# A change to a kernel

A Trainium2 kernel in Tile. Each change is traced through the code before it is run; then its result is given, and at the end why.

## The inputs

From the reference program:

~~~python
D_MODEL = 1024
BATCH = 1
SEQ = 256
DEPTH = 2
HEAD_DIM = 64
RET_HEADS = 4
FOX_HEADS = 4
RWKV_HEADS = 4
RET_W = RET_HEADS * HEAD_DIM
FOX_W = FOX_HEADS * HEAD_DIM
RWKV_W = RWKV_HEADS * HEAD_DIM
RET_CHUNK = 128
FOX_BLOCK = 128
ROPE_BASE = 10000.0
DECAY_LORA = 64
AAA_LORA = 64
GATE_LORA = 128
N_BRANCH = 3
D_FF = -(-(8 * D_MODEL) // (3 * 256)) * 256
NORM_EPS = 1e-6
RET_GN_EPS = 1e-5
RWKV_GN_EPS = 64e-5
RET_COLS = 4 * RET_W
FOX_COLS = 3 * FOX_W + FOX_HEADS
RWKV_COLS = 3 * RWKV_W + DECAY_LORA + AAA_LORA + GATE_LORA
GATE_COLS = N_BRANCH * D_MODEL
IN_COLS = RET_COLS + FOX_COLS + RWKV_COLS + GATE_COLS
kernel_name = "hybrid_retention_fox_rwkv7_gated_block"
_drawn_inputs = setup_inputs
def setup_inputs(seed: int = 0) -> dict:
    key = jax.random.key(seed)
    ks = jax.random.split(key, 32)
    f32 = jnp.float32
    nrm = lambda k, shape, s: (jax.random.normal(k, shape, f32) * s)
    L, D = DEPTH, D_MODEL
    return {
        "x": nrm(ks[0], (BATCH, SEQ, D), 1.0),
        "mix_norm": 1.0 + nrm(ks[1], (L, D), 0.02),
        "w_in": nrm(ks[2], (L, D, IN_COLS), D ** -0.5),
        "ret_gn": 1.0 + nrm(ks[3], (L, RET_W), 0.02),
        "fox_q_norm": 1.0 + nrm(ks[4], (L, HEAD_DIM), 0.02),
        "fox_k_norm": 1.0 + nrm(ks[5], (L, HEAD_DIM), 0.02),
        "fox_f_bias": 2.0 + nrm(ks[6], (L, FOX_HEADS), 0.5),
        "rwkv_mu": jax.random.uniform(ks[7], (L, RWKV_COLS), f32),
        "rwkv_w0": nrm(ks[8], (L, RWKV_W), 0.5),
        "rwkv_w2": nrm(ks[9], (L, DECAY_LORA, RWKV_W), 0.1),
        "rwkv_a0": nrm(ks[10], (L, RWKV_W), 0.1),
        "rwkv_a2": nrm(ks[11], (L, AAA_LORA, RWKV_W), 0.1),
        "rwkv_g2": nrm(ks[12], (L, GATE_LORA, RWKV_W), GATE_LORA ** -0.5),
        "rwkv_k_k": 0.85 + nrm(ks[13], (L, RWKV_W), 0.02),
        "rwkv_k_a": 1.0 + nrm(ks[14], (L, RWKV_W), 0.02),
        "rwkv_r_k": nrm(ks[15], (L, RWKV_W), 0.1),
        "rwkv_gn": 1.0 + nrm(ks[16], (L, RWKV_W), 0.02),
        "p_ret": nrm(ks[17], (L, RET_W, D), RET_W ** -0.5),
        "p_fox": nrm(ks[18], (L, FOX_W, D), FOX_W ** -0.5),
        "p_rwkv": nrm(ks[19], (L, RWKV_W, D), RWKV_W ** -0.5),
        "w_out": nrm(ks[20], (L, D, D), D ** -0.5),
        "ffn_norm": 1.0 + nrm(ks[21], (L, D), 0.02),
        "w_gate_up": nrm(ks[22], (L, D, 2 * D_FF), D ** -0.5),
        "w_down": nrm(ks[23], (L, D_FF, D), D_FF ** -0.5),
    }
def setup_inputs(seed=0):
    import zlib
    import numpy as np
    out = dict(_drawn_inputs(seed))
    spreads = {}
    factors = {'ret_gn': 6.434,
     'fox_q_norm': 8.0,
     'fox_k_norm': 8.0,
     'rwkv_k_k': 64.0,
     'rwkv_k_a': 5.611,
     'rwkv_gn': 6.255,
     'ffn_norm': 4.565}
    for name, (base, spread) in spreads.items():
        noise = np.random.default_rng([zlib.crc32(name.encode()), seed]).standard_normal(out[name].shape)
        drawn = base * np.exp(spread * noise) if base else spread * noise
        out[name] = __import__('jax').numpy.asarray(drawn.astype(out[name].dtype))
    for name, factor in factors.items():
        out[name] = (out[name] * factor).astype(out[name].dtype)
    return out
~~~

## The kernel

This version passes the check below. Parts that the changes do not touch are left out, as marked.

~~~python
from contextlib import ExitStack, nullcontext
import numpy as np
import concourse.bass as bass
import concourse.tile as tile
from concourse import mybir
F32 = mybir.dt.float32
F32R = mybir.dt.float32r
I32 = mybir.dt.int32
BF16 = mybir.dt.bfloat16
AF = mybir.ActivationFunctionType
ALU = mybir.AluOpType
AX = mybir.AxisListType
P = 128
T = 256
DM = 1024
KT = DM // P
DEPTH = 2
HD = 64
DFF = 2816
FT = DFF // P
C = 64
NC = T // C
B = 32
Q = 16
NEG = 1e30
HALF_EXP = -0.5 * float(np.exp(-0.5))
AHEAD = 3
SM = 4
PINS = set()
GUESS = 0x5F08D980
PACE = {'lg': 3, 'pm': 0, 'fox6': 0.0, 'rwkv25': 0.0, 'hp_piece': 4.0, 'hp_gemm': 0.0, 'hp_rwkv': 0.0, 'hp_fox': 0.0, 'hp_ret': 0.0, 'hp_merge': 44.0, 'hp_turn': 0.0, 'gemms0': 3.04, 'gemms1': 3.31, 'gemms2': 5.65, 'gemms3': 3.34, 'gemms4': 32.96, 'gemms5': 10.98, 'rwkv0': 10.21, 'rwkv1': 11.2, 'rwkv2': 8.93, 'rwkv3': 1.29, 'rwkv4': 4.68, 'rwkv5': 0.99, 'rwkv6': 10.9, 'rwkv7': 6.78, 'rwkv8': 3.67, 'rwkv9': 15.39, 'rwkv10': 0.0, 'rwkv11': 0.1, 'rwkv12': 0.0, 'rwkv13': 4.53, 'rwkv14': 10.11, 'rwkv15': 3.46, 'rwkv16': 46.63, 'rwkv17': 6.78, 'rwkv18': 7.88, 'rwkv19': 1.76, 'fox0': 6.98, 'fox2': 4.26, 'fox3': 4.47, 'fox4': 9.38, 'ret0': 2.57, 'ret1': 2.4, 'ret2': 16.22, 'rwkv24': 0.61, 'rwkv22': 8.91, 'rwkv23': 25.79, 'rwkv20': 4.99, 'fox5': 10.77, 'ret4': 6.18, 'ret3': 0.0}
# ... lines 32 to 59 left out
CONSTS = _consts()
C_SHAPE = {"tri": (2, T), "retmask": (4, T), "tinit": (8, Q), "smask": (2, T)}
FETCHED = ("retmask", "cos", "sin", "tinit", "smask")
C_ORDER = [k for k in CONSTS if k not in FETCHED] + list(FETCHED)
C_OFF = {}
_o = 0
for _k in C_ORDER:
    C_OFF[_k] = (_o, CONSTS[_k].shape[1])
    _o += CONSTS[_k].shape[1]
    if _k == C_ORDER[-len(FETCHED) - 1]:
        C_RES = _o
C_TOT = _o
PARAMS = [("mixg", 8), ("ffng", 8), ("mu", 8), ("w0", 2), ("a0", 2), ("kk", 2), ("ka", 2), ("rk", 2),
          ("rgn", 2), ("retgn", 2), ("fq", 1), ("fk", 1), ("fb", 4), ("w2a2", 256), ("g2", 256)]
P_OFF = {}
# ... lines 75 to 78 left out
P_TOT = _o
P_RES = P_OFF["w2a2"][0]
N_IN = 7
def pack_inputs(inp, depth=DEPTH):
    f = {k: np.asarray(v) for k, v in inp.items()}
    out = {}
    def fm(a, n):
        return a.reshape(n, P).T
    out["xt"] = np.ascontiguousarray(f["x"][0].T.reshape(KT, P, T).transpose(1, 0, 2))
    out["const"] = np.concatenate([CONSTS[k] for k in C_ORDER], 1)
    pr = []
    for l in range(depth):
        fb = np.broadcast_to(f["fox_f_bias"][l][None, :], (P, 4))
        cols = {
# ... lines 93 to 96 left out
            "fq": np.tile(f["fox_q_norm"][l], 2)[:, None], "fk": np.tile(f["fox_k_norm"][l], 2)[:, None],
            "fb": fb, "w2a2": np.concatenate([f["rwkv_w2"][l], f["rwkv_a2"][l]], 0), "g2": f["rwkv_g2"][l],
        }
        pr.append(np.concatenate([cols[k] for k, _ in PARAMS], 1))
    out["par"] = np.ascontiguousarray(np.stack(pr))
    def tiles(w, cols, nk):
        return w[:, cols].reshape(nk, P, -1, P).transpose(1, 2, 0, 3)
    R, F, W, G = 0, 1024, 1024 + 772, 1024 + 772 + 1024
# ... lines 105 to 139 left out
class Kernel:
    def __init__(self, ctx, tc, d, depth=DEPTH, debug=None):
# ... lines 142 to 145 left out
        self.cp = e(tc.tile_pool(name="cp", bufs=1))
        self.raw = e(tc.tile_pool(name="raw", bufs=3))
        self.spl = e(tc.tile_pool(name="spl", bufs=4))
        self.xp = e(tc.tile_pool(name="xp", bufs=4))
        self.ps = e(tc.tile_pool(name="ps", bufs=4, space=bass.MemoryType.PSUM))
        self.dr = e(tc.tile_pool(name="dr", bufs=1, space=bass.MemoryType.DRAM))
        self.uid, self.pend = 0, None
        zero = self.cp.tile([P, T], mybir.dt.bfloat16, name="zero")
        nc.vector.memset(zero, 0.0)
        pz = self.ps.tile([P, T], F32, tag="sm", bufs=SM, name="pz")
        for _ in range(20):
            self.mmul(pz, zero[:, 0:P], zero, start=True, stop=True)
        par = [self.cp.tile([P, P_RES], F32, name=f"par{l}") for l in range(depth)]
# ... lines 159 to 161 left out
        w = [self.raw.tile([P, 2080], F32, tag="raw", name=self.nm("raw")) for _ in range(3)]
        nc.sync.dma_start(w[0][:, 0:1024 + KT], d["x0"])
        self.first = self.halves(w[0][:, 512:1024])
        self.gain = w[0][:, 1024:1024 + KT], self.cp.tile([P, KT], F32, name="gain0")
# ... lines 166 to 171 left out
        self.par = par
        self.con = con = self.cp.tile([P, C_RES], F32, name="con")
# ... lines 174 to 182 left out
        self.sink = self.cp.tile([P, 1], F32, name="sink")
# ... lines 184 to 186 left out
    def halves(x):
        return x[:, 0:2 * T].rearrange("p (a t) -> p a t", a=2)
    def xtile(self, name):
        return self.xp.tile([P, 2, T], F32, tag="x", bufs=5, name=name)
    def pinned(self, ins):
        if self.pend in PINS:
            self.tc.keep_in_program_order(ins)
        self.pend = None
        return ins
    def mmul(self, *a, **k):
        return self.pinned(self.nc.tensor.matmul(*a, **k))
    def trans(self, *a, **k):
        return self.pinned(self.nc.tensor.transpose(*a, **k))
    def queue(self, ins, other):
        self.tc.add_manual_dep(ins.ins, other.ins.name, mybir.DependencyInfo(mybir.DependencyClass.NoSync, mybir.DependencyReason.DATA),
                               reason="order")
    def pad(self, pool, n):
        self.nc.gpsimd.memset(pool.tile([P, n], F32, tag="pad", bufs=1, name=self.nm("pad")), 0.0)
    def load_rest(self):
        self.nc.sync.dma_start(self.xt[3], self.d["xt"][:, 6:8, :])
        self.nc.sync.dma_start(self.con, self.d["const"][:, 0:C_RES])
        self.nc.sync.dma_start(self.par[0], self.d["par"][0, :, 0:P_RES])
        self.cast = self.nc.gpsimd.tensor_copy(self.identb, self.c["ident"])
        self.nc.gpsimd.tensor_copy(self.maskb, self.c["foxmask"])
        for l in range(1, self.depth):
            self.nc.sync.dma_start(self.par[l], self.d["par"][l, :, 0:P_RES])
        self.nc.sync.dma_start(self.xt[0], self.d["xt"][:, 0:2, :])
    def dc(self, k):
        o, n = C_OFF[k]
        v = self.d["const"][:, o:o + n]
        return v.rearrange("p (a b) -> p a b", a=C_SHAPE[k][0]) if k in C_SHAPE else v
    def prm(self, l, k, i=0, n=1):
        o, w = P_OFF[k]
        return self.par[l][:, o + i:o + i + n]
    def nm(self, s):
        self.uid += 1
        return f"{s}_{self.uid}"
# ... lines 224 to 253 left out
    def early(self, name):
        n = int(PACE[name])
        return self.tc.high_priority(n) if n > 0 else nullcontext()
    def piece(self):
        with self.early("hp_piece"):
            self._piece()
    def _piece(self):
        nc = self.nc
        if not self.raws:
            src, n, width, o = self.jobs.pop(0)
            if hasattr(src, "shape") and src.shape[-1] == n * width:
                raw = self.raw.tile([P, 2080], F32, tag="raw", name=self.nm("raw"))
# ... lines 266 to 273 left out
        hi = self.spl.tile([P, 1056], F32R, tag="whi", name=self.nm("whi"))
        lo = self.spl.tile([P, 1056], F32R, tag="wlo", name=self.nm("wlo"))
# ... lines 276 to 278 left out
    def block(self):
        return self.cur.pop(0)
    def refill(self, held=0):
        while len(self.ready) <= max(AHEAD - held, 0) and (self.jobs or self.raws):
            self.piece()
        self.cur = self.ready.pop(0)
        self.mid = max(1, 3 * len(self.cur) // 8)
    def mm3(self, out, w, x, first, last, late=False):
        nc = self.nc
        (wh, wl), (xh, xl) = w, x
        self.mmul(out, wh, xh, start=first, stop=False)
        if late:
            wh, wl, xh, xl = wl, wh, xl, xh
        self.mmul(out, wh, xl, start=False, stop=False)
        self.mmul(out, wl, xh, start=False, stop=last)
    def gemm_pair(self, xs, tag="mm", hook=None, at=None):
        ps = self.ps.tile([P, 2, T], F32, tag=tag, bufs=8 - SM if tag == "mm" else SM, name=self.nm("mm"))
# ... lines 296 to 306 left out
    def gemm_halves(self, xs, kcut=None, hook=None, tag="mm"):
        ps = [self.ps.tile([P, T], F32, tag=tag, bufs=8 - SM if tag == "mm" else SM, name=self.nm("mm")) for _ in range(2)]
# ... lines 309 to 320 left out
        for lo, hi in ((0, kcut), (kcut, n)):
# ... lines 322 to 327 left out
    def first_pairs(self, xs):
        ps = [self.ps.tile([P, 2, T], F32, tag=t, bufs=n, name=self.nm("mm")) for t, n in (("sm", SM), ("sm", SM), ("mm", 8 - SM), ("mm", 8 - SM))]
# ... lines 330 to 349 left out
    def gemm_quad(self, xs):
        ps = [self.ps.tile([P, 2, T], F32, tag="mm", bufs=8 - SM, name=self.nm("mm")) for _ in range(2)]
        for kk in range(KT // 2):
            for j in range(2):
                for m in range(2):
                    for k in range(2 * kk, 2 * kk + 2):
                        if not self.cur:
                            self.refill()
                        self.mm3(ps[j][:, m, :], self.block(), xs[k], k == m == 0, k == KT - 1 and m == 1)
        return ps
    @staticmethod
    def run(gen):
        while True:
            try:
                next(gen)
            except StopIteration as e:
                return e.value
    def rsqrt(self, ss, scale, eps, name, op=ALU.add):
        nc = self.nc
        shape = list(ss.shape)
        z, y, u = (self.xp.tile(shape, F32, tag=f"{t}_{name}", bufs=1, name=self.nm(t)) for t in "zyu")
# ... lines 371 to 383 left out
    def head_sums(self, sq, out):
        for t in range(2):
            for a in range(2):
                self.mmul(out[:, t, 2 * a:2 * a + 2], sq[:, a, t * P:(t + 1) * P], self.c["sel"], start=True, stop=True)
    def spread(self, y, out):
        nc = self.nc
        ex = self.t2.tile([P, 2, 4, HD], F32, tag="t2", name=self.nm("ex"))
        nc.scalar.copy(ex, y.unsqueeze(3).broadcast_to([P, 2, 4, HD]))
        for a in range(2):
            for t in range(2):
                self.trans(out[:, a, t * P:(t + 1) * P], ex[:, t, 2 * a:2 * a + 2, :].rearrange("p h d -> p (h d)"),
                                    self.c["ident"])
    def split(self, pool, src, shape, tags, engine=None):
        nc = self.nc
        hi = pool.tile(shape, F32R, tag=tags[0], name=self.nm("hi"))
        lo = pool.tile(shape, F32R, tag=tags[1], name=self.nm("lo"))
        hf = hi.bitcast(F32)
        nc.scalar.copy(hi, src)
        (engine or nc.vector).tensor_tensor(out=lo, in0=src, in1=hf, op=ALU.subtract)
        return hi, lo
    def norm_start(self, l, gname):
        self.nl, self.ng, self.xs, self.sums = l, gname, [], 0
        self.acc = self.xp.tile([P, 2, T], F32, tag="acc", bufs=1, name=self.nm("acc"))
    def norm_add(self, j, sums=True, first=False):
        nc = self.nc
        x = self.first if first else self.xt[j]
        hi = self.xp.tile([P, 2, T], F32R, tag="xh", name=self.nm("xh"))
        lo = self.xp.tile([P, 2, T], F32R, tag="xl", name=self.nm("xl"))
# ... lines 412 to 427 left out
    def norm_sum(self, j):
        nc = self.nc
        self.sums += 1
        if j == 0:
            first = self.nl == 0 and self.ng == "mixg"
            nc.scalar.activation(self.acc, self.first if first else self.xt[j], AF.Square)
        else:
            sq = self.xp.tile([P, 2, T], F32, tag="sq", bufs=1, name=self.nm("sq"))
            nc.scalar.activation(sq, self.xt[j], AF.Square)
            nc.vector.tensor_tensor(out=self.acc, in0=self.acc, in1=sq, op=ALU.add)
    def rstd(self):
# ... lines 439 to 442 left out
        tot = self.xp.tile([P, T], F32, tag="tot", bufs=1, name=self.nm("tot"))
        nc.vector.tensor_tensor(out=tot, in0=acc[:, 0, :], in1=acc[:, 1, :], op=ALU.add)
        pn = self.ps.tile([P, 2], F32, tag="sm", bufs=SM, name=self.nm("pn"))
# ... lines 446 to 449 left out
        self.dg = dg = self.xp.tile([P, T], F32, tag="tot", bufs=1, name=self.nm("dg"))
        for t in range(2):
            nc.vector.tensor_scalar(out=dg[:, t * P:(t + 1) * P], in0=self.c["ident"], scalar1=rn[:, t:t + 1], scalar2=None, op0=ALU.mult)
    def replicate(self):
        nc = self.nc
        pss = self.ps.tile([P, T], F32, tag="sm", bufs=SM, name=self.nm("pss"))
        self.mmul(pss, self.c["tri"][:, 0, P:], self.dg, start=True, stop=True)
        self.rs = self.xp.tile([P, T], F32, tag="rs", bufs=1, name=self.nm("rstd"))
        nc.scalar.copy(self.rs, pss)
    def mm3n(self, out, x, w, s, first, last):
        nc = self.nc
        (wh, wl), (xh, xl) = w, x
        self.mmul(out, xh[:, s], wh, start=first, stop=False)
        self.mmul(out, xh[:, s], wl, start=False, stop=False)
        self.mmul(out, xl[:, s], wh, start=False, stop=last)
    def gemm_n(self, width, xs, name="mv"):
        ps = [self.ps.tile([P, width], F32, tag="mm", bufs=8 - SM, name=self.nm(name)) for _ in range(2)]
        for k in range(KT):
            if not self.cur:
                self.refill()
            w = self.block()
            for t in range(2):
                self.mm3n(ps[t], xs[k], w, slice(t * P, (t + 1) * P), k == 0, k == KT - 1)
            if len(self.cur) == self.mid:
                yield
        return ps
    @staticmethod
    def parts(ps):
        return ((i, ps[i]) for i in range(2)) if isinstance(ps, list) else ((slice(0, 2), ps),)
    def bs(self, ap, o):
        return ap if isinstance(o, int) else self.b2(ap)
    def b2(self, ap):
        return ap.unsqueeze(1).broadcast_to([P, 2, T])
    def layer(self, l):
# ... lines 484 to 493 left out
        with ExitStack() as st:
            e = st.enter_context
            self.big = e(tc.tile_pool(name="big", bufs=1))
            self.pad(self.big, 24)
            self.t2 = e(tc.tile_pool(name="t2", bufs=13))
            self.sm = e(tc.tile_pool(name="sm", bufs=1))
# ... lines 500 to 527 left out
        def step(n):
            try:
                with self.early("hp_" + n):
                    clock[n] += next(run[n])
            except StopIteration:
                del run[n], clock[n]
            for m, g in self.start:
                run[m], clock[m] = g, clock["gemm"]
            self.start = []
# ... lines 537 to 541 left out
    def gemms(self, l, xs, rstd, rn):
# ... lines 543 to 545 left out
        for _ in self.fox_in(l, xs, rn, fx):
# ... lines 547 to 549 left out
        for _ in self.ret_in(l, xs, rstd, rn, rt):
# ... lines 551 to 554 left out
        def gate(b, c):
            ps = yield from self.gemm_pair(xs)
            g = gates[b, c] = self.big.tile([P, 2, T], F32, tag="gate", bufs=8, name=self.nm("gate"))
            nc.vector.tensor_tensor(out=g, in0=ps, in1=self.b2(rstd), op=ALU.mult)
            nc.scalar.activation(g, g, AF.Tanh, scale=0.5)
        def merge(bb, c):
            y = [(self.y[bb][0][:, k, :], self.y[bb][1][:, k, :]) for k in range(2)]
            ps = self.run(self.gemm_pair(y))
            g, m = gates[bb, c], gates[0, c]
            with self.early("hp_merge"):
                nc.vector.scalar_tensor_tensor(out=g, in0=g, scalar=1.0, in1=ps, op0=ALU.add, op1=ALU.mult)
                if bb:
                    nc.vector.tensor_tensor(out=m, in0=m, in1=g, op=ALU.add)
            if bb == 2:
                with self.early("hp_turn"):
                    hi, lo = self.split(self.t2, m, [P, 2, T], ("t2", "t2"))
                self.mx.extend((hi[:, i, :], lo[:, i, :]) for i in range(2))
# ... lines 572 to 591 left out
    def ffn(self, l):
        tc, nc, d = self.tc, self.nc, self.d
        xs = self.xs
        hs = []
        last = l + 1 == self.depth
        with ExitStack() as st:
            e = st.enter_context
            hp = e(tc.tile_pool(name="hp", bufs=1))
            self.pad(hp, 16)
            ft = e(tc.tile_pool(name="ft", bufs=3))
            for j in range(FT // 2):
# ... lines 603 to 610 left out
                t = ft.tile([P, 2, T], F32, tag="t", name=self.nm("t"))
# ... lines 612 to 616 left out
                h = ft.tile([P, 2, T], F32, tag="h", name=self.nm("h"))
# ... lines 618 to 623 left out
            for j in range(4):
                ps = self.gemm_halves(hs) if j == 3 else self.run(self.gemm_pair(hs))
                t = None if last else ft.tile([P, 2, T], F32, tag="t", name=self.nm("t"))
# ... lines 627 to 637 left out
    def t512(self, name, dt=F32):
        return self.t2.tile([P, 2, T], dt, tag="t2", name=self.nm(name))
    def rwkv_in(self, l, xs, rstd, first):
        nc = self.nc
        rav = self.big.tile([P, 2 * NC, 3 * C], F32, tag="q6", bufs=1, name=self.nm("rav"))
# ... lines 643 to 649 left out
        om = self.sm.tile([P, 8], F32, name="om")
        nc.gpsimd.tensor_scalar(out=om, in0=self.prm(l, "mu", 0, 8), scalar1=-1.0, scalar2=1.0, op0=ALU.mult, op1=ALU.add)
        for j in range(4):
            ps = first[j] if j < len(first) else self.run(self.gemm_pair(xs))
            pj = self.big.tile([P, 2, T + 1], F32, tag="pj", bufs=2, name=self.nm("pj"))
# ... lines 655 to 664 left out
    def ch(ap):
        return ap.rearrange("p a (c t) -> p (a c) t", t=C)
    def rwkv(self, l, rw):
        nc, c = self.nc, self.c
        r, k, v, wg, rav, lora = rw
        big, sm = self.big, self.sm
        pt = lambda n: self.ps.tile([P, 2, T], F32, tag="sm", bufs=SM, name=self.nm(n))
        ch = self.ch
        fl = lambda t: t.rearrange("p a t -> p (a t)")
        xw = sm.tile([P, T], F32, name="xw")
        nc.scalar.activation(xw[:64, :], wg[0:64, 0, :], AF.Tanh)
        sg = sm.tile([P, T], F32, name="sg")
# ... lines 677 to 680 left out
        self.pend = "pw"
        pw, pa = pt("pw"), pt("pa")
# ... lines 683 to 685 left out
        hb = sm.tile([P, 12], F32, name="hb")
# ... lines 687 to 693 left out
        self.pend = "pg"
# ... lines 695 to 705 left out
        pp = big.tile([P, 2 * NC, C + 1], F32, name="pdec")
# ... lines 707 to 716 left out
        pn = self.ps.tile([P, 2, 4], F32, tag="sm", bufs=SM, name=self.nm("pnk"))
        self.pend = "pnk"
# ... lines 719 to 722 left out
        self.pend = "pss"
# ... lines 724 to 726 left out
        bk = big.tile([P, 2 * NC, 2 * C], F32, tag="q4", bufs=7, name=self.nm("bk"))
        hs = (slice(0, 64), slice(64, P))
# ... lines 729 to 733 left out
        for h in range(2):
            nc.vector.scalar_tensor_tensor(out=bk[hs[h], :, h * C:(1 + h) * C], in0=ch(ka)[hs[h]], scalar=0.5,
                                           in1=ch(pinv)[hs[h]], op0=ALU.mult, op1=ALU.mult)
        k2 = self.t512("k2")
        for i in range(2):
            nc.scalar.activation(k2[:, i, :], ta[:, i, :], AF.Identity, scale=hb[:, 4 + i:5 + i], bias=hb[:, 6 + i:7 + i])
        nc.vector.tensor_tensor(out=k2, in0=k2, in1=k, op=ALU.mult)
        for h in range(2):
            nc.vector.tensor_tensor(out=bk[hs[h], :, (1 - h) * C:(2 - h) * C], in0=ch(k2)[hs[h]], in1=ch(pinv)[hs[h]], op=ALU.mult)
        nc.vector.tensor_tensor(out=rav[:, :, 0:C], in0=ch(r), in1=pp[:, :, 1:], op=ALU.mult)
        for h in range(2):
            nc.scalar.copy(rav[hs[h], :, (2 - h) * C:(3 - h) * C], ch(v)[hs[h]])
        rs = self.t2.tile([P, 2, NC, C], F32, tag="t2", name=self.nm("rs"))
        r4 = rav.rearrange("p (a c) x -> p a c x", a=2)
        p4 = pp.rearrange("p (a c) x -> p a c x", a=2)
        pend = p4[:, :, 0:NC - 1, C:C + 1].broadcast_to([P, 2, NC - 1, C])
        nc.vector.tensor_tensor(out=rs[:, :, 1:, :], in0=r4[:, :, 1:, 0:C], in1=pend, op=ALU.mult)
        yield PACE["rwkv5"]
# ... lines 752 to 755 left out
        self.pend = "pb"
        pb = pt("pb")
        self.mmul(fl(pb), c["bones"], fl(rkk), start=True, stop=True)
        bon = self.t512("bon")
        nc.vector.tensor_tensor(out=bon, in0=v, in1=pb, op=ALU.mult)
        yield PACE["rwkv7"]
        NU = 4 * NC
        unit = lambda a, q, h: (a * NC + q) * 2 + h
        gg = big.tile([P, NU, 3 * C], F32, name="gg")
        for a in range(2):
            self.pend = "pgm"
            pg2 = [self.ps.tile([P, NC, 2 * C], F32, tag="sm", bufs=SM, name=self.nm("pgm")) for _ in range(2)]
            for q in range(NC):
                cols = (rav[hs[0], a * NC + q, 0:2 * C],
                        rav[hs[1], a * NC + q, :].rearrange("p (x t) -> p x t", t=C)[:, 0:3:2, :])
                for h in range(2):
                    self.mmul(pg2[h][:, q, :], bk[hs[h], a * NC + q, :], cols[h], start=True, stop=True)
            for h in range(2):
                nc.vector.tensor_tensor(out=gg[:, unit(a, 0, h):unit(a + 1, 0, 0):2, C:], in0=pg2[h],
                                        in1=c["gmask"].unsqueeze(1).broadcast_to([P, NC, 2 * C]), op=ALU.mult)
        yield PACE["rwkv8"]
        NP = 2 * NC
        d1 = self.dr.tile([4, 2, NP, Q, Q], F32, name=f"d1_{l}")
        d2 = self.dr.tile([4, 2, NP, Q, Q], F32, name=f"d2_{l}")
        for h in range(2):
            for b in range(4):
                o = b * Q
                nc.sync.dma_start(d1[b, h].rearrange("u s t -> s u t"), gg[64 * h + o:64 * h + o + Q, h::2, 2 * C + o:2 * C + o + Q])
        lt = big.tile([P, Q, Q], F32, name="lt")
        for g4 in range(2):
            nc.sync.dma_start(lt[g4 * 64:(g4 + 1) * 64].rearrange("p s t -> p (s t)"), d1.rearrange("b h u s t -> (b h u) (s t)"))
        nc.gpsimd.memset(lt.rearrange("p s t -> p (s t)")[:, 0:Q * Q:Q + 1], 1.0)
        ti = big.tile([P, 8, Q], F32, name="ti")
        nc.sync.dma_start(ti, self.dc("tinit"))
        tb = big.tile([P, NP, 2, C], F32, tag="q4", bufs=7, name=self.nm("tb"))
        nc.gpsimd.memset(tb, 0.0)
        nn = self.t2.tile([P, NP, C], F32, tag="t2", name=self.nm("nn"))
        for h in range(2):
            nc.vector.tensor_tensor(out=nn[hs[h]], in0=gg[hs[h], h::2, 2 * C:],
                                    in1=c["nmask"][hs[h]].unsqueeze(1).broadcast_to([64, NP, C]), op=ALU.mult)
        idn = c["ident"]
        ma = big.tile([P, NP, 2 * C], F32, tag="q4", bufs=7, name=self.nm("ma"))
        uw = big.tile([P, NU, C], F32, tag="q4", bufs=7, name=self.nm("uw"))
        for which in range(2):
            for a in range(2):
                self.pend = "ptr"
                ptr = self.ps.tile([P, 2 * NC, 64], F32, tag="sm", bufs=SM, name=self.nm("ptr"))
                for q in range(NC):
                    src = bk[:, a * NC + q, :] if which else rav[:, a * NC + q, C:]
                    self.trans(ptr[:, 2 * q:2 * q + 2, :].rearrange("p h d -> p (h d)"), src, idn)
                if which:
                    nc.scalar.copy(gg[:, a * NP:(a + 1) * NP, 0:C], ptr)
                else:
                    mean = sm.tile([P, 2 * NC], F32, tag="mean", bufs=2, name=self.nm("mean"))
                    nc.vector.tensor_reduce(out=mean, in_=ptr, axis=AX.X, op=ALU.add)
                    for h in range(2):
                        nc.scalar.copy(ma[hs[h], a * NC:(a + 1) * NC, C:], ptr[hs[h], h::2, :])
                        o = hs[1 - h]
                        nc.vector.scalar_tensor_tensor(out=uw[o, a * NP + h:(a + 1) * NP:2, :], scalar=-1.0 / HD, in1=ptr[o, h::2, :],
                                                       in0=mean[o, h::2].unsqueeze(2).broadcast_to([64, NC, 64]),
                                                       op0=ALU.mult, op1=ALU.add)
            yield PACE["rwkv9"]
        yield PACE["rwkv10"]
        tmp = big.tile([P, 8, Q], F32, name="ttmp")
        for i in range(1, Q):
            n = i + 1
            nc.vector.tensor_tensor(out=tmp[:, :, 0:n], in0=ti[:, :, 0:n],
                                    in1=lt[:, 0:n, i].unsqueeze(1).broadcast_to([P, 8, n]), op=ALU.mult)
            nc.vector.tensor_reduce(out=ti[:, :, i], in_=tmp[:, :, 0:n], axis=AX.X, op=ALU.add)
            if i % 6 == 0:
                yield PACE["rwkv11"]
        for g4 in range(2):
            nc.sync.dma_start(d2.rearrange("b h u c j -> (b h u) c j")[:, g4 * 8:(g4 + 1) * 8, :].rearrange("q c j -> q (c j)"),
                              ti[g4 * 64:(g4 + 1) * 64].rearrange("p c j -> p (c j)"))
        for h in range(2):
            for b in range(4):
                o = b * Q
                nc.sync.dma_start(tb[64 * h + o:64 * h + o + Q, :, h, o:o + Q], d2[b, h].rearrange("u c j -> c u j"))
        yield PACE["rwkv12"]
        dn = self.t2.tile([P, NP, C], F32, tag="t2", name=self.nm("dn"))
        for h in range(2):
            nc.vector.transpose(dn[hs[h]], tb[hs[h], :, h, :])
        yield PACE["rwkv24"]
        yield PACE["rwkv25"]
        px, pm = (self.ps.tile([P, NP, C], F32, tag="sm", bufs=SM, name=self.nm(n)) for n in ("pn1", "pm"))
        self.pend = "pn1"
        for p in range(NP):
            for h in (1, 0):
                o = hs[1 - h]
                for k in range(2):
                    if k:
                        ins = self.mmul(pm[o, p, :], gg[hs[h], 2 * p + 1 - h, 2 * C:], uw[hs[h], 2 * p + 1 - h, :], start=True, stop=True,
                                        tile_position=(64 * h, 64 - 64 * h))
                    else:
                        ins = self.mmul(px[hs[h], p, :], nn[hs[h], p, :], dn[hs[h], p, :], start=True, stop=True,
                                        tile_position=(64 * h, 64 * h))
                    if p or k or not h:
                        self.tc.keep_in_program_order(ins)
        vn = self.t2.tile([P, NP, C], F32, tag="t2", name=self.nm("vn"))
        nc.scalar.copy(vn, px)
        nc.scalar.copy(ma[:, :, 0:C], pm)
        yield PACE["rwkv13"]
        self.pend = "pn2"
        px = self.ps.tile([P, NP, C], F32, tag="sm", bufs=SM, name=self.nm("pn2"))
        for p in range(NP):
            for h in range(2):
                self.mmul(px[hs[h], p, :], vn[hs[h], p, :], tb[hs[h], p, h, :], start=True, stop=True, tile_position=(64 * h, 64 * h))
        t1 = self.t2.tile([P, NP, B], F32, tag="t2", name=self.nm("t1"))
        lo, hi = (slice(0, B), slice(64, 64 + B)), (slice(B, C), slice(64 + B, P))
        for h in range(2):
            nc.vector.tensor_tensor(out=tb[hs[h], :, h, :], in0=tb[hs[h], :, h, :], in1=px[hs[h]], op=ALU.add)
            nc.vector.transpose(t1[lo[h]], tb[lo[h], :, h, 0:B])
        yield PACE["rwkv23"]
        v1 = self.t2.tile([P, NP, B], F32, tag="t2", name=self.nm("v1"))
        self.pend = "px1"
        px = self.ps.tile([P, NP, B], F32, tag="sm", bufs=SM, name=self.nm("px1"))
        for p in range(NP):
            for h in (1, 0):
                self.mmul(px[hi[h], p, :], gg[lo[h], 2 * p + h, 2 * C + B:], t1[lo[h], p, :], start=True, stop=True,
                                 tile_position=(64 * h, 64 * h + B))
        for h in range(2):
            nc.scalar.copy(v1[hi[h]], px[hi[h]])
        yield PACE["rwkv22"]
        self.pend = "px2"
        px = self.ps.tile([P, NP, B], F32, tag="sm", bufs=SM, name=self.nm("px2"))
        for p in range(NP):
            for h in (1, 0):
                self.mmul(px[lo[h], p, :], v1[hi[h], p, :], tb[hi[h], p, h, B:], start=True, stop=True,
                                 tile_position=(64 * h + B, 64 * h))
        for h in range(2):
            nc.scalar.copy(tb[lo[h], :, h, B:], px[lo[h]])
        yield PACE["rwkv14"]
        wa, pus = self.t2.tile([P, NP, C], F32, tag="t2", name=self.nm("wa")), []
        for a in range(2):
            self.pend = "pu"
            pu = self.ps.tile([P, NC, 2 * C], F32, tag="sm", bufs=SM, name=self.nm("pu"))
            for q in range(NC):
                self.mmul(pu[:, q, :], tb[:, a * NC + q].rearrange("p h t -> p (h t)"), ma[:, a * NC + q, :], start=True, stop=True)
            pus.append(pu)
            nc.scalar.copy(wa[:, a * NC:(a + 1) * NC, :], pu[:, :, C:])
        for a, pu in enumerate(pus):
            for h in range(2):
                nc.scalar.copy(uw[hs[h], a * NP + h:(a + 1) * NP:2, :], pu[hs[h], :, 0:C])
        yield PACE["rwkv15"]
        ar = big.tile([P, 2, NC, 2 * C], F32, tag="q4", bufs=7, name=self.nm("ar"))
        for a in (1, 0):
            self.pend = "par"
            pa = self.ps.tile([P, NC - 1, 2 * C], F32, tag="sm", bufs=SM, name=self.nm("par"))
            for q in range(1, NC):
                for h in range(2):
                    u = unit(a, q, h)
                    self.mmul(pa[hs[h], q - 1, :], wa[hs[h], a * NC + q, :], gg[hs[h], u, 0:2 * C], start=True, stop=True,
                                     tile_position=(h * 64, h * 64))
            nc.vector.tensor_tensor(out=ar[:, a, 1:, :], in0=pa, op=ALU.mult,
                                    in1=p4[:, a, 0:NC - 1, C:C + 1].broadcast_to([P, NC - 1, 2 * C]))
        nc.vector.tensor_tensor(out=ar[:, :, 1:, C:], in0=ar[:, :, 1:, C:], in1=rs[:, :, 1:, :], op=ALU.add)
        yield PACE["rwkv16"]
        self.pend = "pU"
        pu = self.ps.tile([P, 2, NC - 1, 64], F32, tag="sm", bufs=SM, name=self.nm("pU"))
        for q in range(NC - 1):
            for a in range(2):
                for h in range(2):
                    u = unit(a, q, h)
                    self.mmul(pu[hs[h], a, q, :], gg[:, u, 0:C], uw[:, u, :], start=q == a == 0, stop=q == NC - 2 and a == 1,
                                     tile_position=(0, h * 64))
        py = [self.ps.tile([P, 2, 2, C], F32, tag="sm", bufs=SM, name=self.nm("py")) for _ in range(2)]
        for q2 in range(NC // 2):
            for a in range(2):
                for h in range(2):
                    for e in range(2):
                        u = unit(a, 2 * q2 + e, h)
                        self.mmul(py[h][hs[e], q2, a, :], gg[:, u, C:2 * C], uw[:, u, :], start=q2 == a == 0, stop=False,
                                         tile_position=(0, e * 64))
        us = self.t2.tile([P, 2, NC - 1, 64], F32, tag="t2", name=self.nm("us"))
        nc.scalar.copy(us, pu)
        S = [us[:, :, 0, :]]
        yield PACE["rwkv17"]
        for q in range(1, NC - 1):
            self.pend = "pS"
            pS = self.ps.tile([P, 2, 64], F32, tag="sm", bufs=SM, name=self.nm("pS"))
            for a in range(2):
                for h in range(2):
                    self.mmul(pS[hs[h], a, :], ar[hs[h], a, q, 0:C], S[q - 1][hs[h], a, :], start=True, stop=True,
                              tile_position=(h * 64, h * 64))
                nc.vector.scalar_tensor_tensor(out=us[:, a, q, :], in0=S[q - 1][:, a, :], scalar=pp[:, a * NC + q - 1, C:C + 1],
                                               in1=us[:, a, q, :], op0=ALU.mult, op1=ALU.add)
            ns = sm.tile([P, 2, 64], F32, tag="S", bufs=NC - 2, name=self.nm("S"))
            nc.vector.tensor_tensor(out=ns, in0=us[:, :, q, :], in1=pS, op=ALU.add)
            S.append(ns)
            yield PACE["rwkv17"]
        self.pend = "py"
        for q2 in (1, 0):
            for a in range(2):
                for e in (1, 0):
                    for h in range(2):
                        q = 2 * q2 + e
                        if q:
                            self.mmul(py[h][hs[e], q2, a, :], ar[hs[h], a, q, C:], S[q - 1][hs[h], a, :], start=False,
                                             stop=q2 == 1 - e and a == 1, tile_position=(64 * h, e * 64))
        yield PACE["rwkv18"]
        ysq = self.t512("ysq")
# ... lines 957 to 959 left out
        pn = sm.tile([P, 2, 4], F32, name="yss")
        nc.vector.tensor_reduce(out=pn, in_=ysq, axis=AX.X, op=ALU.add)
        y = self.rsqrt(pn, 1.0 / HD, 64e-5, "rv")
        for h in range(2):
            nc.vector.tensor_tensor(out=ysq[:, :, h::2, :], in0=py[h], in1=y[:, :, h::2].unsqueeze(3).broadcast_to([P, 2, 2, HD]),
                                    op=ALU.mult)
        yield PACE["rwkv19"]
        self.pend = "pv"
# ... lines 968 to 978 left out
    def fox_in(self, l, xs, rn, got):
        nc = self.nc
        ps = yield from self.gemm_n(512, xs, "mqk")
        ss = self.sm.tile([P, 2, 8], F32, name="fss")
        for t in range(2):
            sq = self.t2.tile([P, 8, HD], F32, tag="t2", name=self.nm("fsq"))
# ... lines 985 to 991 left out
        for t in range(2):
            n = self.t2.tile([P, 8, HD], F32, tag="t2", name=self.nm("fn"))
# ... lines 994 to 998 left out
        z = self.sm.tile([P, 2, 4], F32, name="fz")
# ... lines 1000 to 1004 left out
    def fox(self, l, fx):
        nc, c = self.nc, self.c
        qk, v, z = fx
        big, sm = self.big, self.sm
        pt = lambda n, shape: self.ps.tile(shape, F32, tag="sm", bufs=SM, name=self.nm(n))
        na, lf = sm.tile([P, 2, 4], F32, name="na"), sm.tile([P, 2, P], F32, name="lf")
# ... lines 1011 to 1015 left out
        qa = big.tile([P, 4, T], F32, tag="qa", bufs=2, name=self.nm("qa"))
        ka = big.tile([P, 4, T], F32, tag="qa", bufs=2, name=self.nm("ka"))
        halves = ((slice(0, 64), 64, 96), (slice(64, P), 0, 32))
        for h, (rows, ra, rb) in enumerate(halves):
# ... lines 1020 to 1024 left out
        self.pend = "pc"
# ... lines 1026 to 1028 left out
        for h, (rows, ra, rb) in enumerate(halves):
# ... lines 1030 to 1044 left out
        pT0 = big.tile([P, 4, T], F32, tag="q4", bufs=7, name=self.nm("pT0"))
        pT1 = self.t2.tile([P, 4, P], F32, tag="t2", name=self.nm("pT1"))
        for t in range(2):
            n = P * (t + 1)
            lg = big.tile([P, 4, T], F32, tag="q4", bufs=7, name=self.nm("lg"))
            nmx = sm.tile([P, 4], F32, tag="nmx", bufs=2, name=self.nm("nmx"))
            sums = sm.tile([P, 4], F32, tag="sums", bufs=2, name=self.nm("sums"))
# ... lines 1052 to 1064 left out
            rc = sm.tile([P, 4], F32, tag="rc", bufs=2, name=self.nm("rc"))
# ... lines 1066 to 1082 left out
        self.pend = "pyf"
        py = pt("pyf", [P, 2, T])
# ... lines 1085 to 1087 left out
    def rows_out(self, py, v, p0, p1):
        for a in (1, 0):
            for first, t, q, p in ((True, 1, slice(P, T), p1), (False, 0, slice(P, T), p0), (True, 0, slice(0, P), p0)):
                for i in (1, 0):
                    h = 2 * a + i
                    self.mmul(py[i * 64:i * 64 + 64, a, q], v(t, h), p[:, h, :] if t else p[:, h, q], start=first,
                                          stop=not first or q.start == 0)
    def ret_in(self, l, xs, rstd, rn, got):
        nc = self.nc
        qk = self.big.tile([P, 4, T], F32, tag="q4", bufs=7, name=self.nm("rqk"))
# ... lines 1098 to 1101 left out
        ps = yield from self.gemm_pair(xs)
        nc.vector.tensor_tensor(out=g, in0=ps, in1=self.b2(rstd), op=ALU.mult)
        pv = yield from self.gemm_n(256, xs)
        v = self.t2.tile([P, 2, 4, 64], F32, tag="t2", name=self.nm("rv"))
# ... lines 1106 to 1108 left out
    def ret(self, l, rt):
        nc, c = self.nc, self.c
        qk, g, v = rt
        big, sm = self.big, self.sm
        fl = lambda t: t.rearrange("p a t -> p (a t)")
        b4 = lambda ap: ap.unsqueeze(1).broadcast_to([P, 4, T])
        sw = big.tile([P, 4, T], F32, tag="q4", bufs=7, name=self.nm("rsw"))
# ... lines 1116 to 1125 left out
        vm = sm.tile([P, 2, 4], F32, name="vm")
# ... lines 1127 to 1133 left out
        gh = sm.tile([P, 2], F32, name="rgh")
        nc.gpsimd.tensor_scalar(out=gh, in0=self.prm(l, "retgn", 0, 2), scalar1=0.5, scalar2=None, op0=ALU.mult)
        sc = big.tile([P, 4, T], F32, tag="q4", bufs=7, name=self.nm("rsc"))
        sc1 = self.t2.tile([P, 4, P], F32, tag="t2", name=self.nm("rsc1"))
        rmask = big.tile([P, 4, T], F32, tag="q4", bufs=7, name=self.nm("rmask"))
        nc.sync.dma_start(rmask, self.dc("retmask"))
        for a in range(2):
            self.pend = "psc"
            ps = [self.ps.tile([P, 384], F32, tag="sm", bufs=SM, name=self.nm("psc")) for _ in range(2)]
# ... lines 1143 to 1151 left out
        self.pend = "pyr"
        py = self.ps.tile([P, 2, T], F32, tag="sm", bufs=SM, name=self.nm("pyr"))
# ... lines 1154 to 1159 left out
        pn = self.ps.tile([P, 2, 4], F32, tag="sm", bufs=SM, name=self.nm("pnr"))
        self.pend = "pnr"
# ... lines 1162 to 1164 left out
        rs = self.ps.tile([P, 2, T], F32, tag="sm", bufs=SM, name=self.nm("pvr"))
        self.pend = "pvr"
# ... lines 1167 to 1172 left out
    def dbg(self, name, l, t):
        ap = self.debug.get((name, l))
        if ap is not None:
            o = self.t512("dbg")
            self.nc.vector.tensor_copy(o, t)
            self.nc.sync.dma_start(ap, o)
def build(tc, d, depth=DEPTH, debug=None):
    with ExitStack() as ctx:
        k = Kernel(ctx, tc, d, depth, debug)
        for l in range(depth):
            k.layer(l)
def kernel(**inputs):
# ... lines 1185 to 1189 left out
    for n, a in packed.items():
        arrays[f"in_{n}"] = a
        d[n] = nc.dram_tensor(f"in_{n}", a.shape, mybir.dt.from_np(a.dtype), kind="ExternalInput").ap()
    d["out"] = nc.dram_tensor("out_0_dram", (P, KT, T), F32, kind="ExternalOutput").ap()
# ... lines 1194 to 1199 left out
~~~

## The check

Each version is built for the chip and then run in the instruction-level simulator with its race detector on. The run must end, and the outputs must be finite and agree with the reference within bounds. A version can fail by a data race, a semaphore race, a deadlock, NaN or inf, wrong values, a read of memory that it has not written, or a refusal by the build. The simulator fills memory that was never written with NaN and refuses most reads of bytes that still belong to an earlier tile. Tile gives a tile its slot at its first write; tiles of one tag take their slots in the order in which the code first writes them, while other ready work may be reordered; a deadlock over slots is found when the kernel is built. The race detector takes semaphore waits and drains, with what follows from them, as order. Queue order serves between TensorE's matmuls and transposes, except in the row-tile case below; on another engine it does not order a compute instruction's write after an earlier compute instruction's read, whatever the distance. It also counts as data races, when nothing orders them, two engines on one PSUM bank and 32-partition quadrant, reads included; two matmuls from different row tiles of one tiling mode into one bank and quadrant; and two Pool instructions in which different Q7 cores both read or both write the same 16 partitions, the cores being counted from each operand's start partition. A wait on an engine's compute instruction covers its earlier compute instructions. Most reads of SBUF or PSUM bytes last written under another tensor's name are refused, padding included.

## Change 1, to the kernel above

~~~diff
--- before.py
+++ after.py
@@ -787,7 +787,7 @@
         nc.gpsimd.memset(lt.rearrange("p s t -> p (s t)")[:, 0:Q * Q:Q + 1], 1.0)
         ti = big.tile([P, 8, Q], F32, name="ti")
         nc.sync.dma_start(ti, self.dc("tinit"))
-        tb = big.tile([P, NP, 2, C], F32, tag="q4", bufs=7, name=self.nm("tb"))
+        tb = self.t2.tile([P, NP, C], F32, tag="t2", name=self.nm("tb"))
         nc.gpsimd.memset(tb, 0.0)
         nn = self.t2.tile([P, NP, C], F32, tag="t2", name=self.nm("nn"))
         for h in range(2):
@@ -830,11 +830,10 @@
         for h in range(2):
             for b in range(4):
                 o = b * Q
-                nc.sync.dma_start(tb[64 * h + o:64 * h + o + Q, :, h, o:o + Q], d2[b, h].rearrange("u c j -> c u j"))
+                nc.sync.dma_start(tb[64 * h + o:64 * h + o + Q, :, o:o + Q], d2[b, h].rearrange("u c j -> c u j"))
         yield PACE["rwkv12"]
         dn = self.t2.tile([P, NP, C], F32, tag="t2", name=self.nm("dn"))
-        for h in range(2):
-            nc.vector.transpose(dn[hs[h]], tb[hs[h], :, h, :])
+        nc.vector.transpose(dn, tb)
         yield PACE["rwkv24"]
         yield PACE["rwkv25"]
         px, pm = (self.ps.tile([P, NP, C], F32, tag="sm", bufs=SM, name=self.nm(n)) for n in ("pn1", "pm"))
@@ -855,59 +854,72 @@
         nc.scalar.copy(vn, px)
         nc.scalar.copy(ma[:, :, 0:C], pm)
         yield PACE["rwkv13"]
+        pr = slice(0, NC), slice(NC, NP)
+        turned = (slice(0, P), 0, slice(0, P)), (hs[0], 1, hs[1]), (hs[1], 1, hs[0])
         self.pend = "pn2"
-        px = self.ps.tile([P, NP, C], F32, tag="sm", bufs=SM, name=self.nm("pn2"))
-        for p in range(NP):
+        px = [self.ps.tile([P, NC, C], F32, tag="sm", bufs=SM, name=self.nm("pn2")) for _ in range(2)]
+        for q in range(NC):
             for h in range(2):
-                self.mmul(px[hs[h], p, :], vn[hs[h], p, :], tb[hs[h], p, h, :], start=True, stop=True, tile_position=(64 * h, 64 * h))
+                for a in range(2):
+                    p = a * NC + q
+                    self.mmul(px[a][hs[h ^ a], q, :], vn[hs[h], p, :], tb[hs[h], p, :], start=True, stop=True, tile_position=(64 * h, 64 * (h ^ a)))
         t1 = self.t2.tile([P, NP, B], F32, tag="t2", name=self.nm("t1"))
         lo, hi = (slice(0, B), slice(64, 64 + B)), (slice(B, C), slice(64 + B, P))
+        for rows, a, src in turned:
+            nc.vector.tensor_tensor(out=tb[rows, pr[a], :], in0=tb[rows, pr[a], :], in1=px[a][src], op=ALU.add)
         for h in range(2):
-            nc.vector.tensor_tensor(out=tb[hs[h], :, h, :], in0=tb[hs[h], :, h, :], in1=px[hs[h]], op=ALU.add)
-            nc.vector.transpose(t1[lo[h]], tb[lo[h], :, h, 0:B])
+            nc.vector.transpose(t1[lo[h]], tb[lo[h], :, 0:B])
         yield PACE["rwkv23"]
         v1 = self.t2.tile([P, NP, B], F32, tag="t2", name=self.nm("v1"))
         self.pend = "px1"
-        px = self.ps.tile([P, NP, B], F32, tag="sm", bufs=SM, name=self.nm("px1"))
-        for p in range(NP):
+        px = [self.ps.tile([P, NC, B], F32, tag="sm", bufs=SM, name=self.nm("px1")) for _ in range(2)]
+        for q in range(NC):
             for h in (1, 0):
-                self.mmul(px[hi[h], p, :], gg[lo[h], 2 * p + h, 2 * C + B:], t1[lo[h], p, :], start=True, stop=True,
-                                 tile_position=(64 * h, 64 * h + B))
-        for h in range(2):
-            nc.scalar.copy(v1[hi[h]], px[hi[h]])
+                for a in range(2):
+                    p = a * NC + q
+                    self.mmul(px[a][hi[h ^ a], q, :], gg[lo[h], 2 * p + h, 2 * C + B:], t1[lo[h], p, :], start=True, stop=True,
+                                     tile_position=(64 * h, 64 * (h ^ a) + B))
+        for a in range(2):
+            for h in range(2):
+                nc.scalar.copy(v1[hi[h], pr[a], :], px[a][hi[h ^ a]])
         yield PACE["rwkv22"]
         self.pend = "px2"
-        px = self.ps.tile([P, NP, B], F32, tag="sm", bufs=SM, name=self.nm("px2"))
-        for p in range(NP):
+        px = [self.ps.tile([P, NC, B], F32, tag="sm", bufs=SM, name=self.nm("px2")) for _ in range(2)]
+        for q in range(NC):
             for h in (1, 0):
-                self.mmul(px[lo[h], p, :], v1[hi[h], p, :], tb[hi[h], p, h, B:], start=True, stop=True,
-                                 tile_position=(64 * h + B, 64 * h))
-        for h in range(2):
-            nc.scalar.copy(tb[lo[h], :, h, B:], px[lo[h]])
+                for a in range(2):
+                    p = a * NC + q
+                    self.mmul(px[a][lo[h ^ a], q, :], v1[hi[h], p, :], tb[hi[h], p, B:], start=True, stop=True,
+                                     tile_position=(64 * h + B, 64 * (h ^ a)))
+        for a in range(2):
+            for h in range(2):
+                nc.scalar.copy(tb[lo[h], pr[a], B:], px[a][lo[h ^ a]])
         yield PACE["rwkv14"]
-        wa, pus = self.t2.tile([P, NP, C], F32, tag="t2", name=self.nm("wa")), []
+        wa = self.t2.tile([P, NP, C], F32, tag="t2", name=self.nm("wa"))
+        self.pend = "pu"
+        pus = [self.ps.tile([P, NC, 2 * C], F32, tag="sm", bufs=SM, name=self.nm("pu")) for _ in range(2)]
+        for q in range(NC):
+            for h in range(2):
+                for a in range(2):
+                    self.mmul(pus[a][hs[h ^ a], q, :], tb[hs[h], a * NC + q, :], ma[hs[h], a * NC + q, :], start=True, stop=True,
+                              tile_position=(64 * h, 64 * (h ^ a)))
+        for rows, a, src in turned:
+            nc.scalar.copy(wa[rows, pr[a], :], pus[a][src, :, C:])
         for a in range(2):
-            self.pend = "pu"
-            pu = self.ps.tile([P, NC, 2 * C], F32, tag="sm", bufs=SM, name=self.nm("pu"))
-            for q in range(NC):
-                self.mmul(pu[:, q, :], tb[:, a * NC + q].rearrange("p h t -> p (h t)"), ma[:, a * NC + q, :], start=True, stop=True)
-            pus.append(pu)
-            nc.scalar.copy(wa[:, a * NC:(a + 1) * NC, :], pu[:, :, C:])
-        for a, pu in enumerate(pus):
             for h in range(2):
-                nc.scalar.copy(uw[hs[h], a * NP + h:(a + 1) * NP:2, :], pu[hs[h], :, 0:C])
+                nc.scalar.copy(uw[hs[h], a * NP + h:(a + 1) * NP:2, :], pus[a][hs[h ^ a], :, 0:C])
         yield PACE["rwkv15"]
         ar = big.tile([P, 2, NC, 2 * C], F32, tag="q4", bufs=7, name=self.nm("ar"))
-        for a in (1, 0):
-            self.pend = "par"
-            pa = self.ps.tile([P, NC - 1, 2 * C], F32, tag="sm", bufs=SM, name=self.nm("par"))
-            for q in range(1, NC):
-                for h in range(2):
-                    u = unit(a, q, h)
-                    self.mmul(pa[hs[h], q - 1, :], wa[hs[h], a * NC + q, :], gg[hs[h], u, 0:2 * C], start=True, stop=True,
-                                     tile_position=(h * 64, h * 64))
-            nc.vector.tensor_tensor(out=ar[:, a, 1:, :], in0=pa, op=ALU.mult,
-                                    in1=p4[:, a, 0:NC - 1, C:C + 1].broadcast_to([P, NC - 1, 2 * C]))
+        self.pend = "par"
+        pas = [self.ps.tile([P, NC - 1, 2 * C], F32, tag="sm", bufs=SM, name=self.nm("par")) for _ in range(2)]
+        for q in range(1, NC):
+            for h in range(2):
+                for a in range(2):
+                    self.mmul(pas[a][hs[h ^ a], q - 1, :], wa[hs[h], a * NC + q, :], gg[hs[h], unit(a, q, h), 0:2 * C], start=True, stop=True,
+                              tile_position=(64 * h, 64 * (h ^ a)))
+        for rows, a, src in turned:
+            nc.vector.tensor_tensor(out=ar[rows, a, 1:, :], in0=pas[a][src], op=ALU.mult,
+                                    in1=p4[rows, a, 0:NC - 1, C:C + 1].broadcast_to([rows.stop - rows.start, NC - 1, 2 * C]))
         nc.vector.tensor_tensor(out=ar[:, :, 1:, C:], in0=ar[:, :, 1:, C:], in1=rs[:, :, 1:, :], op=ALU.add)
         yield PACE["rwkv16"]
         self.pend = "pU"
~~~

### Trace

1. Hunks in order.
- Hunk 1: `tb` goes from `[P, NP, 2, C]` in tag "q4" to `[P, NP, C]` in tag "t2" (`bufs=13`); the memset stays.
- Hunk 2: the `d2` to `tb` DMA drops index `h`; two transposes into `dn` become one over 128 partitions.
- Hunk 3a: `pr`, `turned`; "pn2" becomes two PSUM tiles `[P, NC, C]`, output half `h ^ a`.
- Hunk 3b: "px1" and "px2" likewise, two tiles `[P, NC, B]` each.
- Hunk 3c: "pu" goes from one K=128 matmul per pair to two K=64 tiled matmuls; both tiles fill together.
- Hunk 3d: "par" likewise, two tiles filled together; `ar` written through `turned`.

2. Shapes. NC=4, NP=8, C=64, B=32. `tb` is 8×64×4 = 2048 bytes per partition, equal to `t512` (2×256×4), so the "t2" slot does not grow. PSUM tiles: "pn2" 1024 B, "px1"/"px2" 512 B, "pu" 4×128×4 = 2048 B, "par" 1536 B; each is padded to one bank.

3. Is all of `tb` written before it is read? `nc.gpsimd.memset(tb, 0.0)` covers all 128×8×64 values under the name `tb`. The DMAs then fill rows `64h+o..+16`, columns `o..o+16`. Rows of head h in the new `tb` equal the old `tb[hs[h], :, h, :]`. `nc.vector.transpose(dn, tb)` works on 32×32 blocks per partition group, so one call over 128 partitions gives the same blocks as the two calls; source and output both start at partition 0.

4. Values of "pu". The old matmul contracted 128 rows of `tb[:, p]` laid out `(h t)`; rows of head h were zero in columns of head 1−h, never written after the memset. Output rows `hs[h]` were thus `tb[hs[h], p, h, :].T @ ma[hs[h], p, :]`, which is the new matmul. The new form reads the same `ma` bytes.

5. The swap. For a=0, head h lands in `hs[h]`; for a=1, in `hs[1-h]`. `turned` entry `(hs[0], 1, hs[1])` reads head 0 from partitions 64–127 and `(hs[1], 1, hs[0])` reads head 1 from 0–63: consistent. The copies use `px[a][hi[h ^ a]]`, `px[a][lo[h ^ a]]`, `pus[a][hs[h ^ a]]`, matching their writers. `p = a*NC + q` matches `pr[a]`, and `pas[a][.., q - 1, :]` matches `ar[rows, a, 1:, :]`.

6. Tile positions. "px1", h=1, a=1: operands at `lo[1]` start 64, output `hi[0]` starts 32, position (64, 32). h=0, a=1: (0, 96), output `hi[1]` starts 96. "px2", h=1, a=0: operands `hi[1]` start 96, output `lo[1]` 64, position (96, 64). h=0, a=1: (32, 64), output `lo[1]`. All agree with the start partitions.

7. Do two row tiles write one bank and quadrant of one tile? "pn2", q=0: h0a0 row 0 into `px[0]` 0–63; h0a1 row 0 into `px[1]` 64–127; h1a0 row 64 into `px[0]` 64–127; h1a1 row 64 into `px[1]` 0–63. The same map holds for q=1..3. Each (bank, quadrant) has one row tile. "px1": `px[0]` quadrant 1 row 0, quadrant 3 row 64; `px[1]` quadrant 3 row 0, quadrant 1 row 64. "px2", "pu", "par" have the same one-to-one form. Every matmul has `start=True, stop=True`, so cleared written-bits harm no open group.

8. Reused banks. A new tile gets a slot after the release of the former tile, which depends on all its accessors. Each "pn2" tile is read over 128 partitions by the VectorE adds after its matmuls; "px1"/"px2" quadrants written are each read by the ScalarE copies. Each of the new tiles has readers on one engine only, so no ScalarE/VectorE pair meets on a bank. No unwritten PSUM is read: `pas[0]` rows 0–127 are written by h=0 and h=1.

9. Legality of the shifted operands. `tensor_tensor(out=tb[0:64], in0=tb[0:64], in1=px[1][64:128])` has one SBUF input and one PSUM input. The Trainium skill, "VectorE: DVE Perf Modes", ties the refusal and the hang to SBUF inputs that start apart; a PSUM input is outside both, and its hold model tracks SBUF and PSUM start quadrants separately. The `ar` product has `pas` in PSUM and `p4[rows]` in SBUF starting with the output; the broadcast uses `rows.stop - rows.start` = 128 or 64. One PSUM tensor input per instruction. The ScalarE copies move whole 32- or 64-partition ranges between starts 0/32/64/96; the Trainium skill does not say more on an input and output with different starts, so a small doubt on the build remains.

10. PSUM slots, tag "sm", SM=4. Each changed stage now needs two slots at once, since the a loop is innermost. The earlier `px, pm` are released by the copies to `vn` and `ma`, which need no new "sm" slot. The passing `rwkv` needs up to `py` (2) plus `pS` or `pu` later on, three at once, above the new two. The generators `fox` and `ret` share the tag; what they hold across yields lies in left-out lines. Tiles written earlier in program order are released by readers that could wait on later tiles only if two or more stay open across these yields, as three slots taken would be needed to block a pair.

11. SBUF slots, tag "t2", 13 slots. `tb` is first written by the memset before "rwkv9" and last read by the "pu" matmuls before "rwkv15". RWKV's own live "t2" tiles from printed lines: `bon` (read late), `rs` (read at the `ar` add), `tb`, `nn`, `dn`, `vn`, then `t1`, `v1`, `wa`. At "pn1": `bon, rs, tb, nn, dn, vn` = 6, formerly 5. At "pu": `bon, rs, tb, wa` = 4. The gate tile and others from left-out lines add to this, as do `fox` (`pT1`, `fsq`, `fn`), `ret` (`rv`, `sc1`), `spread` and `split` outputs. Is 13 exceeded? The peak rises by one only if the kernel's peak falls inside "rwkv8"–"rwkv15"; that window is long. The total cannot be formed: `layer`, `fox`, `ret`, `rwkv_in` are partly left out. Tag "q4" loses one user, which only eases it.

12. Ordering. No manual wait is removed; `PINS` is empty, so `self.pend` has no effect. Read/write order on `tb` (memset, DMA, transpose, add, copy, matmul) comes from Tile's dependency tracking. The memset is a single Pool instruction on its own tile starting at partition 0.

13. Weighing. Values, indices and tile positions agree with the old computation (steps 3–6). The riskiest new access is the interleaving of row tiles 0 and 64 into two banks, closed by output `hs[h ^ a]` with `tile_position=(64 * h, 64 * (h ^ a))`. The open risk is a slot deadlock at build, from one more long-lived "t2" tile or paired "sm" tiles; by the printed lines the changed stages need 6 of 13 and 2 of 4 and show no cycle. The forecast is a pass, with deadlock the likeliest alternative.

Verdict before the run: it passes the check (chance of passing: 62 in 100).

### Result

The version passed the check.

## Why change 1 passed

A near version failed with a data race:

~~~text
PsumBankConflict: PSUM bank conflict (core 0): PE WRITE(pn2_265_1825) and the earlier PE WRITE(pn2_265_1825) both use PSUM bank 3, partitions 64-95, and nothing orders them: the earlier instruction is PE instruction #1130 and engine PE is only synchronized with PE instructions through #1121. PSUM collision: two Tensor Engine matmuls from different row tiles (stationary operands at SBUF partitions 0 and 64, tiling mode 64x64) write the same PSUM bank quadrant (partitions 64-127 and 64-127) without ordering. The PE array runs different row tiles of one tiling mode concurrently; on trn2 this is NRT error 1004 (PSUM_COLLISION) at 4 or more fp32 columns per matmul and silently wrong sums at 1-2 c [cut]
~~~

From that version to this one (the hunks that bear on the fault; one other is left out):

~~~diff
--- before.py
+++ after.py
@@ -858,14 +858,14 @@
         turned = (slice(0, P), 0, slice(0, P)), (hs[0], 1, hs[1]), (hs[1], 1, hs[0])
         self.pend = "pn2"
-        px = self.ps.tile([P, NP, C], F32, tag="sm", bufs=SM, name=self.nm("pn2"))
+        px = [self.ps.tile([P, NC, C], F32, tag="sm", bufs=SM, name=self.nm("pn2")) for _ in range(2)]
         for q in range(NC):
             for h in range(2):
                 for a in range(2):
                     p = a * NC + q
-                    self.mmul(px[hs[h ^ a], p, :], vn[hs[h], p, :], tb[hs[h], p, :], start=True, stop=True, tile_position=(64 * h, 64 * (h ^ a)))
+                    self.mmul(px[a][hs[h ^ a], q, :], vn[hs[h], p, :], tb[hs[h], p, :], start=True, stop=True, tile_position=(64 * h, 64 * (h ^ a)))
         t1 = self.t2.tile([P, NP, B], F32, tag="t2", name=self.nm("t1"))
         lo, hi = (slice(0, B), slice(64, 64 + B)), (slice(B, C), slice(64 + B, P))
         for rows, a, src in turned:
-            nc.vector.tensor_tensor(out=tb[rows, pr[a], :], in0=tb[rows, pr[a], :], in1=px[src, pr[a], :], op=ALU.add)
+            nc.vector.tensor_tensor(out=tb[rows, pr[a], :], in0=tb[rows, pr[a], :], in1=px[a][src], op=ALU.add)
         for h in range(2):
             nc.vector.transpose(t1[lo[h]], tb[lo[h], :, 0:B])
~~~

The weak place is the output swap `hs[h ^ a]`, which sends both row tiles to both halves of the partitions. In the near version "pn2" is one tile `[P, NP, C]`, 8×64×4 = 2048 bytes per partition, one bank. At q=0, the matmul h=0, a=1 (operands at partition 0) and the matmul h=1, a=0 (operands at partition 64) both write `hs[1]`, partitions 64–127, in columns `p` = 4 and 0. That is likely the pair in the message: "stationary operands at SBUF partitions 0 and 64", "partitions 64-127 and 64-127".

The rule comes from the message, and the Trainium skill, "PSUM — Partial Sum Buffer", agrees: matmuls of different row tiles of one tiling mode collide on one bank and quadrant unless software orders them. Queue order does not.

The line that keeps this version right is `px = [self.ps.tile([P, NC, C], ...) for _ in range(2)]` with output `px[a][hs[h ^ a], q, :]`. With `a` fixed per bank, `h ^ a` is one-to-one in `h`, so each quadrant has one row tile. "px1", "px2", "pu" and "par" have the same form. The other hunk that separates the near version from this one is not printed, and the message names only "pn2".

The original kernel's single `px` was protected by its output `px[hs[h], p, :]`, with the operands at `hs[h]` too. Behaviour on the chip: not run.

The trace in hindsight. Step 7 decided it. Step 13 named the riskiest access but credited `hs[h ^ a]` and `tile_position`; both stand in the failing version too, and the closing line is the per-`a` tile `px[a]`.

Step 6 holds: "px1" at h=1, a=1 has `tile_position` (64, 32), and its other three positions agree with the start partitions as well. Step 11's counts, 6 against 5 and 4, hold for the printed lines.

Steps 10 and 11 rested on left-out lines. Step 10 miscounts in "two or more stay open": with `SM = 4`, a pair is blocked only when three slots are held, as the same sentence goes on to say. The result settles the slot doubts on "sm" and "t2", and step 9's doubt about shifted start partitions, for the build and the simulator.

To carry over. When a change moves tiled matmul outputs to other PSUM partitions, list for each PSUM tile and 32-partition quadrant the row tiles that write it. Disjoint columns in one bank do not separate two row tiles; separate live tiles or disjoint quadrants do.
